# A change to a kernel

A Trainium2 kernel in raw Bass. Each change is traced through the code before it is run; then its result is given, and at the end why.

## The inputs

From the reference program:

~~~python
D_MODEL = 1024
BATCH = 1
SEQ = 1024
DEPTH = 1
EPS = 1e-6
RWKV_HEADS = 8
RWKV_HEAD_DIM = 64
D_RWKV = RWKV_HEADS * RWKV_HEAD_DIM
DECAY_LORA = 64
AAA_LORA = 64
GATE_LORA = 128
LN_X_EPS = 64e-5
MLA_HEADS = 8
QK_NOPE_DIM = 64
QK_ROPE_DIM = 32
QK_HEAD_DIM = QK_NOPE_DIM + QK_ROPE_DIM
V_HEAD_DIM = 64
D_MLA = MLA_HEADS * V_HEAD_DIM
Q_LORA = 256
KV_LORA = 128
ROPE_THETA = 10000.0
Q_BLOCK = 128
RWKV_COLS = 3 * D_RWKV + DECAY_LORA + AAA_LORA + GATE_LORA
MLA_COLS = Q_LORA + KV_LORA + QK_ROPE_DIM
N_BRANCHES = 2
D_IN = RWKV_COLS + MLA_COLS + N_BRANCHES * D_MODEL
D_BRANCH = 512
N_GROUPS = 4
EXPERTS_PER_GROUP = 8
N_EXPERTS = N_GROUPS * EXPERTS_PER_GROUP
TOP_K = 2
D_EXPERT = 256
kernel_name = "hybrid_rwkv7_mla_hmoe_adaln_block"
~~~

The reference program's inputs, by name, type and shape:

~~~text
x: float32 [1, 1024, 1024]
c: float32 [1, 1024]
positions: int32 [1, 1024]
w_ada: float32 [1, 1024, 6144]
b_ada: float32 [1, 6144]
g_norm_mix: float32 [1, 1024]
w_in: float32 [1, 1024, 4256]
mu_shift: float32 [1, 1792]
w0: float32 [1, 512]
w_decay_up: float32 [1, 64, 512]
a0: float32 [1, 512]
w_a_up: float32 [1, 64, 512]
w_g_up: float32 [1, 128, 512]
k_k: float32 [1, 512]
k_a: float32 [1, 512]
r_k: float32 [1, 8, 64]
ln_x_w: float32 [1, 512]
ln_x_b: float32 [1, 512]
g_q_a: float32 [1, 256]
w_uq: float32 [1, 256, 768]
g_kv_a: float32 [1, 128]
w_ukv: float32 [1, 128, 1024]
q_norm: float32 [1, 96]
k_norm: float32 [1, 96]
w_branch: float32 [1, 2, 512, 1024]
w_out: float32 [1, 1024, 1024]
g_norm_ffn: float32 [1, 1024]
w_router_group: float32 [1, 1024, 4]
b_router_group: float32 [1, 4]
w_router_expert: float32 [1, 1024, 32]
b_router_expert: float32 [1, 32]
w_e_gate: float32 [1, 32, 1024, 256]
w_e_up: float32 [1, 32, 1024, 256]
w_e_down: float32 [1, 32, 256, 1024]
~~~

## The kernel

This version passes the check below. Parts that the changes do not touch are left out, as marked.

~~~python
import math
from contextlib import ExitStack, contextmanager
import numpy as np
import concourse.bass as bass
from concourse import mybir
P = 128
D = 1024
SEQ = 1024
KD = D // P
NT = SEQ // P
EPS = 1e-6
HEADS = 8
N = 64
D_RWKV = HEADS * N
CT = D_RWKV // P
RWKV_COLS = 3 * D_RWKV + 64 + 64 + 128
RT = RWKV_COLS // P
# ... lines 18 to 22 left out
NE, NG, EPG, FE = 32, 4, 8, 256
# ... lines 24 to 38 left out
CHUNK = 64
# ... lines 40 to 102 left out
def lay_out(inputs):
    a = {n: np.asarray(v) for n, v in inputs.items()}
    o = dict(a)
    cols = [a[n].reshape(-1, P).T for n in
# ... lines 107 to 112 left out
    o["w_gates"] = tiles(w[:, :, GATE0:])
# ... lines 114 to 132 left out
class Chain:
    def __init__(self, eng, sem, base=0, credit=0):
        self.eng, self.sem, self.base, self.n = eng, sem, base, credit
    def __call__(self, ins):
        self.n += 1
        ins.then_inc(self.sem, 1)
        self.eng.wait_ge(self.sem, self.base + self.n)
def build(nc, x, c, w_ada, b_ada, g_norm_mix, g_norm_ffn, w_decay_up, w_a_up, w_g_up, g_q_a, w_uq, g_kv_a,
          w_ukv, w_out, w_e_gate, w_e_up, w_e_down, pcol, w_rwkv, w_mla, w_gates, w_br, pos, w_router, b_router,
          qk_gain, consts, route, norm_sel, out):
    h_dram = nc.dram_tensor("h_spill", (P, KD * SEQ), f32, kind="Internal").ap()
    mod_dram = nc.dram_tensor("mod_rows", (1, 6 * D), f32, kind="Internal").ap()
# ... lines 145 to 150 stand in the diff
    with ctx:
        def sb(st, name, shape, dt=f32):
            return st.enter_context(nc.sbuf_tensor(name, shape, dt))
        taken = []
        gu_in = [ctx.enter_context(nc.semaphore(f"gu_in{i}")) for i in range(WB)]
# ... lines 156 to 163 stand in the diff
        def alias(name, shape, dt=f32r):
            with ExitStack() as st:
                return sb(st, name, shape, dt)
        def sem(st, name):
            taken.append(st.enter_context(nc.semaphore(name)))
            return taken[-1]
        def sems(st, *names):
            return [sem(st, n) for n in names]
        def slots(st, name, n):
            return [sem(st, f"{name}{i}") for i in range(n)]
# ... lines 174 to 183 left out
        CH = 2 * D // 512
        ps = ctx.enter_context(nc.psum_tensor("ps", [P, 8, 512], f32))
# ... lines 186 to 188 left out
        v_lo7 = alias("v_lo7", [P, CT, SEQ])
        YTM = sb(ctx, "YTM", [P, CT, SEQ])
# ... lines 191 to 224 left out
        class Rows:
# ... lines 226 to 231 left out
            def cols(self, j):
# ... lines 233 to 236 left out
            def load(self, sp, i):
                if i >= self.room:
                    sp.wait_ge(self.mm, i - self.room + 1)
                at = slice(i // KD * self.width, (i // KD + 1) * self.width)
                src = w_ada_v[:, i % KD, self.col:self.col + 2 * D].rearrange("p (j n) -> p j n", j=CH)[:, :, at]
                sp.dma_start(self.wbuf[:, i % self.room], src).then_inc(self.w_in[i % self.room], 16)
            def products(self, pe, i):
# ... lines 244 to 246 left out
                k, at = i % KD, slice(i // KD * self.width, (i // KD + 1) * self.width)
# ... lines 248 to 259 left out
        def high_part(dst, src):
            return nc.scalar.activation(dst, src, ACT.Copy)
        def low_part(dst, src, hi):
            return nc.vector.tensor_tensor(dst, src, hi.bitcast(f32), ALU.subtract)
        def three(out, wt, mov, k, kn):
            nc.tensor.matmul(out, wt[0], mov[0], start=(k == 0), stop=False)
            nc.tensor.matmul(out, wt[0], mov[1], start=False, stop=False)
            return nc.tensor.matmul(out, wt[1], mov[0], start=False, stop=(k == kn - 1))
# ... lines 268 to 417 left out
                    def weights(b, count):
                        act.wait_ge(wr_in[b], count)
                        high_part(wr_h[:, b], wr[:, b]).then_inc(w_hi, 1)
# ... lines 421 to 537 left out
                    def weights(b, count):
                        dve.wait_ge(w_hi, count)
                        low_part(wr_l[:, b], wr[:, b], wr_h[:, b]).then_inc(w_lo, 1)
# ... lines 541 to 892 left out
        with phase() as st:
# ... lines 894 to 944 left out
            with nc.Block() as block:
# ... lines 946 to 1182 left out
                def _(pe):
# ... lines 1184 to 1318 left out
                    def state_inputs(q, part):
                        if part == 0:
                            wait("mp_ev", q, 2)
                        for c_ in range(CT):
                            at = slice(c_ * N, (c_ + 1) * N)
                            for ch, rows in enumerate(CHROWS):
                                for h in (2 * c_, 2 * c_ + 1):
# ... lines 1326 to 1329 left out
                                    else:
                                        m = nc.tensor.matmul(ps[half, AB[ch], at], tok_rows(q, 1, h)[rows],
                                                             tok_rows(q, 2, h)[rows], start=False, stop=False,
                                                             skip_group_check=True)
# ... lines 1334 to 1413 left out
        with phase() as st:
# ... lines 1415 to 1432 left out
            with nc.Block() as block:
                @block.sync
                def _(sp):
# ... lines 1436 to 1440 left out
                    for half in range(2):
                        sp.wait_ge(fin, NT * (half + 1))
                        at = slice(half * 512, (half + 1) * 512)
# ... lines 1444 to 1446 left out
                def _(dve):
                    link = Chain(dve, dch)
                    for t in range(NT):
                        hs = slice(t * HEADS, (t + 1) * HEADS)
# ... lines 1451 to 1466 left out
                    for t in range(NT + 2):
                        if t < NT:
                            hs = slice(t * HEADS, (t + 1) * HEADS)
# ... lines 1470 to 1504 left out
                def _(pe):
                    pe.wait_ge(wg_in, 16)
                    for t in range(NT):
# ... lines 1508 to 1517 left out
                                                 Z(GL)[:, t * P:(t + 1) * P], start=True, stop=True)
                        m.then_inc(gm, 1)
# ... lines 1520 to 1541 stand in the diff
                prob = sb(st, "prob", [P, 2, SEQ])
                pT = sb(st, "pT", [P, 4, NT, P])
                sb(st, "zT_tail", [P, RT * (SEQ + 1) - HEADS * SEQ - 2 * SEQ - 4 * NT * P])
                sb(st, "kT_place6", [P, HEADS, SEQ])
# ... lines 1546 to 1552 stand in the diff
                causalr = sb(st, "causalr", [P, P], f32r)
                nmax = sb(st, "nmax", [P, HEADS * NT])
                rsum = sb(st, "rsum", [P, HEADS * NT])
                split_hi, split_lo, masks, s_mm, nm, e_s, rec, rb, tp_lo, tp_hi, tp_d, tp_a, av, o_ev, o_mul = sems(
                    st, "split_hi", "split_lo", "masks", "s_mm", "nm", "e_s", "rec", "rb", "tp_lo", "tp_hi", "tp_d", "tp_a", "av", "o_ev", "o_mul")
# ... lines 1558 to 1564 left out
                NU = len(units)
                first = [sum(len(v) for v in units[:u]) for u in range(NU + 1)]
# ... lines 1567 to 1573 left out
                index = {pair: m for m, pair in enumerate(pairs)}
                def users(u):
                    return max(index[h // 2, i] for h, i, o in units[u])
                def score(u, i, o):
                    bank = 2 * (u % 2)
                    return ps[:, bank:bank + 2].rearrange("p a n -> p (a n)")[:, o * P:(o + i + 1) * P]
                with nc.Block() as block:
                    @block.sync
                    def _(sp):
                        for p in range(1, HEADS // 2):
                            load_pair(sp, p)
                        gate_weights(sp, 0, 0)
                        for j in range(KD // PIECE):
# ... lines 1587 to 1592 stand in the diff
                            if u % (NU // 4) == 0:
                                pe.wait_ge(pair_in[u // (NU // 4)], 48)
                            if u >= 2:
                                pe.wait_ge(e_s, first[u - 1])
                            for h, i, o in units[u]:
                                q = qT[0:QKD, h, i * P:(i + 1) * P]
                                kT_ = kT[0:QKD, h]
                                at, end = o * P, (o + i) * P
                                while at < end:
                                    to = min(end, (at // 512 + 1) * 512)
                                    nc.tensor.matmul(ps[:, 2 * (u % 2) + at // 512, at % 512:at % 512 + to - at], q,
                                                     kT_[:, at - o * P:to - o * P], start=True, stop=True)
                                    at = to
# ... lines 1606 to 1608 left out
                        def turn(u):
                            pe.wait_ge(e_s, first[u + 1])
                            for half, (done, free) in enumerate(((tp_lo, tp_d), (tp_hi, tp_a))):
                                if u:
                                    pe.wait_ge(free, u)
                                for k in range(4):
                                    at = (4 * half + k) * P
# ... lines 1616 to 1618 left out
                        def values(m):
                            p, i = pairs[m]
                            bank = 6 + m % 2
# ... lines 1622 to 1664 left out
                    def _(act):
                        def exponentials(u):
                            if u >= 2:
                                act.wait_ge(tp_hi, u - 1)
                            for h, i, o in units[u]:
                                n = where[h, i][2]
                                at = 2 * index[h // 2, i] + h % 2
                                act.wait_ge(nm, first[u + 1])
                                nc.scalar.activation(prob[:, u % 2, o * P:(o + i + 1) * P], score(u, i, o), ACT.Exp,
# ... lines 1674 to 1685 stand in the diff
                        nc.scalar.activation(causalr[:], C("causal"), ACT.Copy).then_inc(masks, 1)
                        exponentials(0)
                        for u in range(NU):
# ... lines 1689 to 1691 left out
                            nc.scalar.activation(pT[:, u % 4, 4:].rearrange("p k n -> p (k n)"), ps[:, 5], ACT.Copy)\
# ... lines 1693 to 1695 left out
                            if 0 <= u - SPLIT_AT < len(SPLITS):
                                split_high(u - SPLIT_AT)
                    @block.vector
                    def _(dve):
                        def peaks(u):
                            for h, i, o in units[u]:
                                n = where[h, i][2]
                                dve.wait_ge(s_mm, first[u + 1])
# ... lines 1704 to 1714 left out
                            nc.vector.reciprocal(rsum[:, 2 * m:2 * m + 2], rsum[:, 2 * m:2 * m + 2]).then_inc(rec, 1)
                        def split_low(n):
# ... lines 1717 to 1723 stand in the diff
                            dve.wait_ge(av, m + 1)
                            if m >= 2:
                                dve.wait_ge(o_mul, m - 1)
# ... lines 1727 to 1742 left out
        lg = YTM[:, 3, 0:NT * (NG + NE)].rearrange("p (t n) -> p t n", t=NT)
        xst = ctx.enter_context(ExitStack())
        yr = alias("yr7", [P, NT, D])
        x1 = sb(xst, "x1", [P, NT, D])
        with phase() as st:
            s7 = ExitStack()
            M = alias("M", [P, 2, KD, SEQ])
            G = sb(s7, "G", [P, 2, KD, SEQ])
# ... lines 1751 to 1780 stand in the diff
            block = body.enter_context(nc.Block())
            @block.sync
            def _(sp):
# ... lines 1784 to 1800 stand in the diff
                sp.wait_ge(b_mm, 2 * KD)
                sp.dma_start(x1[:], x[0].rearrange("(t p) d -> p t d", p=P)).then_inc(x_in7, 16)
                sp.wait_ge(mod_out, 16 * 2 * CH)
                sp.dma_start(gt, mod_dram[:, 2 * D:3 * D].broadcast_to([P, D])).then_inc(gt_in, 16)
                sp.dma_start(shf, mod_dram[:, 3 * D:4 * D].broadcast_to([P, D])).then_inc(mods, 16)
                sp.dma_start(scf[:], mod_dram[:, 4 * D:5 * D].broadcast_to([P, D])).then_inc(mods, 16)
                sp.dma_start(wr[:], w_router).then_inc(mods, 16)
                sp.dma_start(br_[:], b_router.broadcast_to([P, NG + NE])).then_inc(mods, 16)
                for t in range(NT - 1):
                    sp.wait_ge(h2_s, t + 1)
# ... lines 1811 to 1855 stand in the diff
                    if u:
                        pe.wait_ge(tr_ev, 2 * u)
                    else:
                        pe.wait_ge(mer, 2 * KD)
# ... lines 1860 to 1864 left out
                def logits(u):
                    pe.wait_ge(tr_ev, 2 * u + 2)
                    if u:
                        pe.wait_ge(lg_s, u)
# ... lines 1869 to 1871 left out
                    m.then_inc(lmm, 1)
                for t in range(NT):
                    if t >= 2:
                        pe.wait_ge(o_ev, t - 1)
                    rows = slice(t * P, (t + 1) * P)
                    for k in range(KD):
                        if t and k == 6:
                            row_transposes(t - 1)
                        if t == 0:
                            pe.wait_ge(m_lo, k + 1)
                            pe.wait_ge(wo_lo, k + 1)
# ... lines 1883 to 1889 stand in the diff
                row_transposes(NT - 1)
                logits(NT - 1)
            @block.scalar
            def _(act):
                def weights(b, count):
                    act.wait_ge(w_in[b], count)
# ... lines 1896 to 1932 stand in the diff
                    for g in range(2):
                        act.wait_ge(tr, 2 * u + g + 1)
                        if u:
                            act.wait_ge(lmm, u)
                        nc.scalar.activation(h2T[:, 4 * g:4 * g + 4].rearrange("p a b -> p (a b)"),
                                             ps[:, 4 + g], ACT.Copy).then_inc(tr_ev, 1)
                for t in range(NT):
                    if t:
                        columns(t - 1)
                    act.wait_ge(o_add, t + 1)
                    nc.scalar.activation(wraw[:, t % 2], x1[:, t], ACT.Square, accum_out=ss[:, t:t + 1])\
                      .then_inc(ssq, 1)
                    act.wait_ge(msq, t + 1)
# ... lines 1946 to 1948 left out
            def _(dve):
                def weights(b, count):
                    dve.wait_ge(w_hi, count)
                    low_part(wl[:, b], wraw[:, b], wh[:, b]).then_inc(w_lo, 1)
# ... lines 1953 to 1973 stand in the diff
                    nc.vector.tensor_tensor(g[0], g[0], g[1], ALU.add).then_inc(m_add, 1)
                def merged(m):
                    dve.wait_ge(m_hi, m + 1)
                    g = [g_[:, bass.ds(m, 1)].rearrange("p a n -> p (a n)") for g_ in (ml, G[:, 0], mh)]
# ... lines 1978 to 1988 stand in the diff
                    out_weights(2 * b)
                    out_weights(2 * b + 1)
                    merged(KD - 2 + b)
                for k in range(CT, KD):
                    out_weights(k)
                dve.wait_ge(gt_in, 16)
                dve.wait_ge(x_in7, 16)
                dve.wait_ge(mods, 64)
                def logits(u):
                    dve.wait_ge(lmm, u + 1)
                    nc.vector.tensor_tensor(lg[:, u], ps[:, 6, 0:NG + NE], br_[:], ALU.add).then_inc(lg_s, 1)
# ... lines 2000 to 2065 left out
            GB = (2, 3)
# ... lines 2067 to 2074 left out
            OVER_W = tuple((NE + b) % WB for b in range(B))
# ... lines 2076 to 2283 left out
                def gates(m, b):
                    act.wait_ge(gmm, m + 1)
                    nc.scalar.activation(sg[:, b], ps[:, GB[b], 0:FE], ACT.Sigmoid).then_inc(sg_s, 1)
# ... lines 2287 to 2310 left out
            def _(dve):
# ... lines 2312 to 2315 left out
                G, E = lg[:, :, 0:NG], lg[:, :, NG:]
# ... lines 2317 to 2454 left out
~~~

## The check

Each version is built for the chip and then run in the instruction-level simulator with its race detector on. The run must end, and the outputs must be finite and agree with the reference within bounds. A version can fail by a data race, a semaphore race, a deadlock, NaN or inf, wrong values, a read of memory that it has not written, or a refusal by the build. The simulator fills memory that was never written with NaN and refuses most reads of bytes that still belong to an earlier tile. The race detector takes semaphore waits and drains, with what follows from them, as order. Queue order serves between TensorE's matmuls and transposes, except in the row-tile case below; on another engine it does not order a compute instruction's write after an earlier compute instruction's read, whatever the distance. It also counts as data races, when nothing orders them, two engines on one PSUM bank and 32-partition quadrant, reads included; two matmuls from different row tiles of one tiling mode into one bank and quadrant; and two Pool instructions in which different Q7 cores both read or both write the same 16 partitions, the cores being counted from each operand's start partition. A wait on an engine's compute instruction covers its earlier compute instructions. Most reads of SBUF or PSUM bytes last written under another tensor's name are refused, padding included.

## Change 1, to the kernel above

~~~diff
--- before.py
+++ after.py
@@ -145,6 +145,7 @@
     qk_dram = nc.dram_tensor("qk_cols", (QKD, 2 * HEADS * SEQ), f32, kind="Internal").ap()
     v_dram = nc.dram_tensor("value_rows", (P, NT * D_RWKV), f32, kind="Internal").ap()
     yr_dram = nc.dram_tensor("rwkv_rows", (P, CT * SEQ), f32, kind="Internal").ap()
+    yv_dram = nc.dram_tensor("latent_rows", (P, CT * SEQ), f32, kind="Internal").ap()
     h2_dram = nc.dram_tensor("h2_rows", (SEQ, D), f32, kind="Internal").ap()
     y_dram = nc.dram_tensor("expert_rows", (2 * SEQ, D), f32, kind="Internal").ap()
     ctx = ExitStack()
@@ -156,8 +157,10 @@
         dn_in = [ctx.enter_context(nc.semaphore(f"dn_in{i}")) for i in range(WB)]
         xg_in = [ctx.enter_context(nc.semaphore(f"xg_in{i}")) for i in range(XSLOTS)]
         r_in = [ctx.enter_context(nc.semaphore(f"r_in{i}")) for i in range(2 * NT)]
-        w_in7 = [ctx.enter_context(nc.semaphore(f"w_in7{i}")) for i in range(2)]
+        w_in7 = [[ctx.enter_context(nc.semaphore(f"w_in7{s_}{i}")) for i in range(2)] for s_ in range(2)]
         h_in7 = [ctx.enter_context(nc.semaphore(f"h_in7{i}")) for i in range(KD // PIECE)]
+        v_in7 = [ctx.enter_context(nc.semaphore(f"v_in7{i}")) for i in range(CT)]
+        v_kept = ctx.enter_context(nc.semaphore("v_kept"))
         mod_out = ctx.enter_context(nc.semaphore("mod_out"))
         y_out4 = ctx.enter_context(nc.semaphore("y_out4"))
         pair_in = [ctx.enter_context(nc.semaphore(f"pair_in{i}")) for i in range(HEADS // 2)]
@@ -1520,22 +1523,26 @@
                         rows2.products(pe, t)
         zst.close()
         with ExitStack() as st:
-            sb(st, "x1_place", [P, NT, D])
-            sb(st, "G_place", [P, 2, KD, SEQ])
+            tr12 = alias("tr12", [P, 2, 2, CT, 512])
+            tf12 = sb(st, "tf12", [P, 2, 2, CT, 512])
+            raw7 = sb(st, "raw7", [P, 2, KD, SEQ])
             hs = alias("hs", [P, 2, KD, SEQ])
             hraw = sb(st, "hraw", [P, 2, KD, SEQ])
-            wh = alias("wh7", [P, 2, 1024])
-            sb(st, "gt7_place", [P, 2, 1024])
-            wl = alias("wl7", [P, 2, 1024])
-            wraw = sb(st, "wraw7", [P, 2, 1024])
+            small_r = alias("small_r", [P, 5, 512])
+            small = sb(st, "small7", [P, 5, 512])
+            wlow = alias("wlow7", [P, 2, 2, 1024])
+            wraws = sb(st, "wraws7", [P, 2, 2, 1024])
+        tr3, tf3 = (v.rearrange("p c s -> p (c s)").rearrange("p (a c n) -> p a c n", a=2, c=CT) for v in (v_lo7[:], YTM[:]))
+        wh0 = small_r[:, 3:5].rearrange("p k n -> p (k n)")
+        wl, wraw = wlow[:, 0], wraws[:, 0]
+        wh = small_r[:, 0:4].rearrange("p (b k) n -> p b (k n)", b=2)
         hh, hl = hs[:, 0], hs[:, 1]
         KLATE = 3
-        SPLITS = [None, None] + list(range(KLATE, KD))
+        SPLITS = [None] + list(range(KLATE, KD))
         SPLIT_AT = 24
         h_pieces = h_dram.rearrange("p (k s) -> p k s", k=KD)
         def gate_weights(sp, i, br):
-            src = w_gates[bass.ds(i + br * KD, 1)].rearrange("a p k n -> (a p) (k n)")
-            sp.dma_start(wraw[:, br], src).then_inc(w_in7[br], 16)
+            sp.dma_start(wraws[:, i % 2, br], w_gates[i + br * KD].rearrange("p k n -> p (k n)")).then_inc(w_in7[i % 2][br], 16)
         with ExitStack():
             with phase() as st:
                 sb(st, "qT_place", [P, HEADS, SEQ])
@@ -1546,7 +1553,7 @@
                 sb(st, "vv_place6", [P, NT, HEADS, N])
                 sb(st, "yT_place", [P, CT, SEQ])
                 sb(st, "row_place", [P, 512])
-                sb(st, "prefetch_place", [P, 45056 - RT * (SEQ + 1) - HEADS * SEQ - NT * D_RWKV - CT * SEQ - 512])
+                sb(st, "prefetch_place", [P, 40960 - RT * (SEQ + 1) - HEADS * SEQ - NT * D_RWKV - CT * SEQ - 512])
                 ob = sb(st, "ob", [P, 2, 2 * P])
                 rbc = sb(st, "rbc", [P, 2, 2, N])
                 identr = sb(st, "identr", [P, P], f32r)
@@ -1587,6 +1594,11 @@
                             rows = slice(PIECE * j, PIECE * (j + 1))
                             sp.dma_start(hraw[:, 1, rows], h_pieces[:, rows]).then_inc(h_in7[j], 16)
                         gate_weights(sp, 0, 1)
+                        for br in range(2):
+                            gate_weights(sp, 1, br)
+                        for p in range(HEADS // 2):
+                            sp.wait_ge(o_mul, NT * (p + 1))
+                            sp.dma_start(yv_dram[:, p * SEQ:(p + 1) * SEQ], YTM[:, p]).then_inc(v_kept, 16)
                     @block.tensor
                     def _(pe):
                         def scores(u):
@@ -1674,12 +1686,12 @@
                                                      bias=nmax[:, n:n + 1], accum_out=rsum[:, at:at + 1]).then_inc(e_s, 1)
                         def split_high(n):
                             k = SPLITS[n]
+                            act.wait_ge(y_out4, 32)
+                            act.wait_ge(mod_out, 16 * 2 * CH)
                             if k is None:
-                                act.wait_ge(w_in7[n], 16)
-                                high_part(wh[:, n], wraw[:, n]).then_inc(split_hi, 1)
+                                act.wait_ge(w_in7[0][n], 16)
+                                high_part(wh0, wraw[:, n]).then_inc(split_hi, 1)
                             else:
-                                act.wait_ge(y_out4, 32)
-                                act.wait_ge(mod_out, 16 * 2 * CH)
                                 act.wait_ge(h_in7[k // PIECE], 16)
                                 high_part(hh[:, k], hraw[:, 1, k]).then_inc(split_hi, 1)
                         nc.scalar.activation(identr[:], C("ident"), ACT.Copy).then_inc(masks, 1)
@@ -1717,7 +1729,7 @@
                             k = SPLITS[n]
                             dve.wait_ge(split_hi, n + 1)
                             if k is None:
-                                low_part(wl[:, n], wraw[:, n], wh[:, n]).then_inc(split_lo, 1)
+                                low_part(wl[:, n], wraw[:, n], wh0).then_inc(split_lo, 1)
                             else:
                                 low_part(hl[:, k], hraw[:, 1, k], hh[:, k]).then_inc(split_lo, 1)
                         def out_rows(m):
@@ -1751,30 +1763,68 @@
             sb(s7, "hraw_place", [P, 2, KD, SEQ])
             gt7 = sb(s7, "gt7", [P, 2, 1024])
             gt = gt7[:, 0]
-            sb(s7, "wraw7_place", [P, 2, 1024])
             shf = gt7[:, 1]
-            scf = sb(s7, "scf", [P, D])
-            h2T = sb(s7, "h2T", [P, KD, P])
             wr = sb(s7, "wr8", [P, KD, NG + NE])
             br_ = sb(s7, "br8", [P, NG + NE])
             ss = sb(s7, "ss8", [P, NT])
+            sb(s7, "small_rest", [P, 512 - (KD + 1) * (NG + NE) - NT])
+            sb(s7, "wraw7_place", [P, 2, 1024])
+            scf = sb(s7, "scf", [P, D])
+            h2T = sb(s7, "h2T", [P, KD, P])
             h2 = YTM[:, 0:3]
             yl, yh = yr[:, 0:CT], yr[:, CT:2 * CT]
             ml, mh = M[:, 0], M[:, 1]
-            vh = hs[:, 0, 0:CT]
             wo_l = hs[:, 1]
+            wh1 = M[:, 0, KD - 1]
+            def vh(k):
+                return hs[:, 0, k::CT, 0:512]
             def wo_h(k):
-                return hs[:, 0, (k + CT) % KD]
-            y_in, wo_in, gt_in, x_in7, w_hi, w_lo, h_hi, h_lo, y_hi, y_lo, v_hi, v_lo, g_mm, g_ev, b_mm, mer, m_add, \
+                a = 512 if k < CT else 0
+                return hs[:, 0, 2 * (k % CT):2 * (k % CT) + 2, a:a + 512]
+            def in_halves(ap):
+                return ap.rearrange("p (a n) -> p a n", a=2)
+            wo_in, gt_in, x_in7, w_hi, w_lo, h_hi, h_lo, y_hi, y_lo, v_hi, v_lo, g_mm, g_ev, b_mm, mer, m_add, \
                 m_hi, m_lo, wo_hi, wo_lo, o_mm, o_ev, o_add, mods, ssq, msq, root, h2_s, h2_mid, tr, tr_ev, lmm, lg_s, \
-                inv = sems(
-                    st, "y_in7", "wo_in", "gt_in7", "x_in7", "w_hi", "w_lo", "h_hi", "h_lo", "y_hi", "y_lo", "v_hi",
+                inv, t_sum, t_hi, t_lo, s_sum, ev_a, g_add = sems(
+                    st, "wo_in", "gt_in7", "x_in7", "w_hi", "w_lo", "h_hi", "h_lo", "y_hi", "y_lo", "v_hi",
                     "v_lo", "g_mm", "g_ev", "b_mm", "mer", "m_add", "m_hi", "m_lo", "wo_hi", "wo_lo", "o_mm",
-                    "o_ev7", "o_add", "mods", "ssq8", "msq", "root8", "h2_s", "h2_mid", "tr8", "tr_ev8", "lmm", "lg_s", "inv8")
+                    "o_ev7", "o_add", "mods", "ssq8", "msq", "root8", "h2_s", "h2_mid", "tr8", "tr_ev8", "lmm", "lg_s", "inv8", "t_sum", "t_hi",
+                    "t_lo", "s_sum", "ev_a", "g_add")
+            raw_in = slots(st, "raw_in7", 2)
+            y_in = slots(st, "y_in7", CT)
             h2_out = slots(st, "h2_out", 3)
             h2_v = h2_dram.rearrange("(t p) d -> t p d", p=P)
-            w_in, h_in = w_in7, h_in7
-            N_GATES = 2 * KD
+            w_in = w_in7[0]
+            A11, A12, A21, A22 = ((br, slice(h * 512, h * 512 + 512)) for br in range(2) for h in range(2))
+            S2, S3, S4 = range(3)
+            RAW = (slice(2, 2 + CT), slice(2, 2 + CT))
+            h11, h12, h21, h22 = (raw7[:, half, RAW[half], n * 512:(n + 1) * 512] for half in range(2) for n in range(2))
+            T1, T2, T3 = tf12[:, 0], tf12[:, 1], tf3
+            FACTORS = (A11, A21, S2, A12, S3, S4, A22)
+            P1, P5, P6, P2, P7, P3, P4 = range(7)
+            BANK = (0, 2, 0, 1, 0, 3, 0)
+            SUM3, SUM1, SUM2, SUM4 = range(1, 5)
+            def number(i, j):
+                return 7 * (i - 1) + j
+            def done(i, j):
+                return 3 + number(i, j)
+            def evacuated(i):
+                return 2 + 3 * i
+            def quadrant(hi, k0, n):
+                return hs[:, 1 - hi, k0:k0 + CT, n * 512:(n + 1) * 512]
+            def factor(i, j, low=False):
+                f = FACTORS[j]
+                if j in (P6, P7, P3):
+                    return (small_r if low else small)[:, f]
+                return (wlow if low else wraws)[:, i % 2, f[0], f[1]]
+            def factor_hi(i, j):
+                return small_r[:, 3 + number(i, j) % 2]
+            def moving(j):
+                if j in (P5, P6, P7):
+                    t_ = {P5: tr12[:, 0], P6: tr12[:, 1], P7: tr3}[j]
+                    return t_[:, 1], t_[:, 0]
+                k0, n = {P1: (0, 0), P2: (CT, 0), P3: (CT, 1), P4: (0, 1)}[j]
+                return quadrant(True, k0, n), quadrant(False, k0, n)
             def flat(ap):
                 return ap.rearrange("p a n -> p (a n)")
             body = ExitStack()
@@ -1784,17 +1834,28 @@
                 def branch_weights(i, b):
                     src = w_br[bass.ds(i, 1)].rearrange("a p b k n -> (a p) (b k n)")
                     sp.dma_start(wraw[:, b], src).then_inc(w_in[b], 16)
+                for half in range(2):
+                    sp.dma_start(raw7[:, half, RAW[half]], h_pieces[:, half * CT:(half + 1) * CT]).then_inc(raw_in[half], 16)
+                for i in range(2, KD):
+                    sp.wait_ge(g_mm, 2 if i == 2 else done(i - 2, P4))
+                    for br in range(2):
+                        gate_weights(sp, i, br)
+                sp.wait_ge(g_mm, done(KD - 2, P4))
+                for b in range(2):
+                    branch_weights(b, b)
                 sp.wait_ge(y_out4, 32)
-                sp.dma_start(flat(x1[:, 0:CT]), yr_dram).then_inc(y_in, 16)
-                with sp.Fori(0, KD - 1) as i:
-                    for br in range(2):
-                        sp.wait_ge(g_mm, 2 * i + (br + 1))
-                        gate_weights(sp, i + 1, br)
+                sp.wait_ge(g_mm, done(KD - 1, P5))
+                for k in range(CT):
+                    sp.dma_start(x1[:, k], yr_dram[:, k * SEQ:(k + 1) * SEQ]).then_inc(y_in[k], 16)
+                sp.wait_ge(g_mm, done(KD - 1, P7))
+                for k in range(CT):
+                    sp.dma_start(YTM[:, k], yv_dram[:, k * SEQ:(k + 1) * SEQ]).then_inc(v_in7[k], 16)
+                sp.wait_ge(g_mm, done(KD - 1, P4))
+                sp.dma_start(hraw[:, 1], w_out[0].rearrange("(k p) n -> p k n", p=P)).then_inc(wo_in, 16)
                 for b in range(2):
-                    sp.wait_ge(g_mm, N_GATES - 1 + b)
-                    branch_weights(b, b)
-                sp.dma_start(hraw[:, 1], w_out[0].rearrange("(k p) n -> p k n", p=P)).then_inc(wo_in, 16)
-                with sp.Fori(0, KD // 2 - 1) as i:
+                    sp.wait_ge(b_mm, 3 + b)
+                    branch_weights(2 + b, b)
+                with sp.Fori(1, KD // 2 - 1) as i:
                     for b in range(2):
                         sp.wait_ge(b_mm, 4 * i + (2 * b + 2))
                         branch_weights(2 * i + (2 + b), b)
@@ -1811,45 +1872,67 @@
                     sp.dma_start(h2_v[t], h2[:, t % 3]).then_inc(h2_out[t % 3], 16)
             @block.tensor
             def _(pe):
-                def gate_tile(i, br, first):
-                    if not first:
-                        pe.wait_ge(w_lo, 2 * i + (br - 1))
-                        pe.wait_ge(g_ev, 2 * i + (br - 1))
+                def whole_gate(br):
                     for j, k in enumerate([*range(KLATE, KD), *range(KLATE)]):
-                        if first and br == 0 and k < KLATE:
+                        if br == 0 and k < KLATE:
                             pe.wait_ge(h_lo, k + 1)
+                        if br and j == 0:
+                            pe.wait_ge(w_lo, 1)
                         cols = slice(k * P, (k + 1) * P)
                         for n in range(2):
                             at = slice(n * 512, (n + 1) * 512)
-                            m = three(ps[:, 4 * br + n], (wh[:, br, cols], wl[:, br, cols]),
+                            m = three(ps[:, 2 * br + n], ((wh0, wh1)[br][:, cols], wl[:, br, cols]),
                                       (hh[:, k, at], hl[:, k, at]), j, KD)
                     m.then_inc(g_mm, 1)
+                def product(i, j):
+                    pe.wait_ge(w_lo, number(i, j) + 2)
+                    if i == 1 and j in (P5, P6, P7, P4):
+                        pe.wait_ge(t_lo, (P5, P6, P7, P4).index(j) + 1)
+                    if j == P1 and i >= 2:
+                        pe.wait_ge(g_ev, evacuated(i - 2))
+                    if j in (P6, P7, P4):
+                        pe.wait_ge(ev_a, 3 * (i - 1) + (P6, P7, P4).index(j) + 1)
+                    hi, lo = factor_hi(i, j), factor(i, j, True)
+                    mov_hi, mov_lo = moving(j)
+                    out_t = ps[:, 4 * (i % 2) + BANK[j]]
+                    fresh = j in (P1, P5, P2, P3)
+                    for k in range(CT):
+                        cols = slice(k * P, (k + 1) * P)
+                        nc.tensor.matmul(out_t, hi[:, cols], mov_hi[:, k], start=(fresh and k == 0), stop=False,
+                                         skip_group_check=True)
+                        nc.tensor.matmul(out_t, hi[:, cols], mov_lo[:, k], start=False, stop=False,
+                                         skip_group_check=True)
+                        m = nc.tensor.matmul(out_t, lo[:, cols], mov_hi[:, k], start=False, stop=(k == CT - 1),
+                                             skip_group_check=True)
+                    m.then_inc(g_mm, 1)
                 for br in range(2):
-                    gate_tile(0, br, True)
-                with pe.Fori(1, KD) as i:
-                    for br in range(2):
-                        gate_tile(i, br, False)
-                def branch_tile(i, b, first):
-                    pe.wait_ge(w_lo, 2 * i + (b - 1 + N_GATES))
-                    for br, mov in enumerate(((yh, yl), (vh, v_lo7))):
-                        if first:
-                            pe.wait_ge(v_lo if br else y_lo, 1)
-                            if br == 0:
-                                pe.wait_ge(g_ev, N_GATES - 1 + b)
-                        else:
-                            pe.wait_ge(mer, 4 * i + (2 * b + br - 3))
-                        for n in range(2):
-                            at = slice(n * 512, (n + 1) * 512)
-                            for k in range(CT):
-                                cols = slice((br * CT + k) * P, (br * CT + k + 1) * P)
-                                m = three(ps[:, 4 * b + 2 * br + n], (wh[:, b, cols], wl[:, b, cols]),
-                                          (mov[0][:, k, at], mov[1][:, k, at]), k, CT)
-                        m.then_inc(b_mm, 1)
-                for b in range(2):
-                    branch_tile(0, b, True)
+                    whole_gate(br)
+                for i in range(1, KD):
+                    for j in range(7):
+                        product(i, j)
+                def branch_part(i, b, br):
+                    mov = ((yh, yl), (None, v_lo7))[br]
+                    for n in range(2):
+                        at = slice(n * 512, (n + 1) * 512)
+                        for k in range(CT):
+                            cols = slice((br * CT + k) * P, (br * CT + k + 1) * P)
+                            high = vh(k)[:, n] if br else mov[0][:, k, at]
+                            m = three(ps[:, 4 * b + 2 * br + n], (wh[:, b, cols], wl[:, b, cols]), (high, mov[1][:, k, at]),
+                                      k, CT)
+                    m.then_inc(b_mm, 1)
+                for br in range(2):
+                    pe.wait_ge(v_lo if br else y_lo, CT)
+                    for b in range(2):
+                        if br == 0:
+                            pe.wait_ge(w_lo, b + 2 + 7 * (KD - 1))
+                            pe.wait_ge(g_ev, evacuated(KD - 2 + b))
+                        branch_part(0, b, br)
                 with pe.Fori(1, KD // 2) as i:
                     for b in range(2):
-                        branch_tile(i, b, False)
+                        pe.wait_ge(w_lo, 2 * i + (b + 2 + 7 * (KD - 1)))
+                        for br in range(2):
+                            pe.wait_ge(mer, 4 * i + (2 * b + br - 3))
+                            branch_part(i, b, br)
                 pe.wait_ge(mer, 2 * KD - 2)
                 def row_transposes(u):
                     pe.wait_ge(h2_s, u + 1)
@@ -1883,7 +1966,7 @@
                         for n in range(2):
                             at = slice(n * 512, (n + 1) * 512)
                             m = three(ps[:, 2 * (t % 2) + n], (mh[:, k, rows], ml[:, k, rows]),
-                                      (wo_h(k)[:, at], wo_l[:, k, at]), k, KD)
+                                      (wo_h(k)[:, n], wo_l[:, k, at]), k, KD)
                     m.then_inc(o_mm, 1)
                     if t:
                         logits(t - 1)
@@ -1896,37 +1979,98 @@
                     high_part(wh[:, b], wraw[:, b]).then_inc(w_hi, 1)
                 for k in range(KLATE):
                     high_part(hh[:, k], hraw[:, 1, k]).then_inc(h_hi, 1)
-                act.wait_ge(y_in, 16)
-                high_part(yh, x1[:, 0:CT]).then_inc(y_hi, 1)
-                def gate(i, br):
-                    act.wait_ge(g_mm, 2 * i + (br + 1))
-                    out_t = G[:, br, bass.ds(i, 1)].rearrange("p a n -> p (a n)")
-                    nc.scalar.activation(out_t, flat(ps[:, 4 * br:4 * br + 2]), ACT.Sigmoid).then_inc(g_ev, 1)
-                with act.Fori(0, KD - 1) as i:
-                    for br in range(2):
-                        gate(i, br)
-                        weights(br, i * 16 + 32)
-                for br in range(2):
-                    gate(KD - 1, br)
-                    if br:
-                        high_part(vh, YTM[:]).then_inc(v_hi, 1)
-                    weights(br, KD * 16 + 16)
+                def factor_high(i, j):
+                    act.wait_ge(g_mm, max(1, 1 + number(i, j)))
+                    sums = {P5: SUM1, P6: SUM2, P7: SUM3, P3: SUM4}
+                    if j in sums:
+                        act.wait_ge(s_sum, 4 * (i - 1) + sums[j])
+                    else:
+                        act.wait_ge(w_in7[i % 2][FACTORS[j][0]], 16 * (i // 2 + 1))
+                    high_part(factor_hi(i, j), factor(i, j)).then_inc(w_hi, 1)
+                act.wait_ge(w_in[1], 16)
+                high_part(wh1, wraw[:, 1]).then_inc(w_hi, 1)
+                def sum_high(n):
+                    act.wait_ge(t_sum, (1, 2, 4, 3)[n])
+                    if n == 3:
+                        act.wait_ge(g_mm, 2)
+                    dst, src = ((tr12[:, 0, 1], T1[:, 0]), (tr12[:, 1, 1], T2[:, 0]), (tr3[:, 1], T3[:, 0]),
+                                (quadrant(True, 0, 1), h21))[n]
+                    high_part(dst, src).then_inc(t_hi, 1)
+                def whole_gate(br):
+                    act.wait_ge(g_mm, br + 1)
+                    nc.scalar.activation(G[:, br, 0], flat(ps[:, 2 * br:2 * br + 2]), ACT.Sigmoid).then_inc(g_ev, 1)
+                def kept(i, n):
+                    if i == 2 and n == 0:
+                        act.wait_ge(t_lo, 4)
+                    act.wait_ge(g_mm, done(i, (P1, P6, P7)[n]))
+                    dst = (G[:, 0, i, 0:512], G[:, 0, i, 512:], G[:, 1, i, 512:])[n]
+                    nc.scalar.activation(dst, ps[:, 4 * (i % 2)], ACT.Copy).then_inc(ev_a, 1)
+                def second_gate(i):
+                    act.wait_ge(g_add, 4 * (i - 1) + 3)
+                    nc.scalar.activation(G[:, 1, i, 512:], G[:, 1, i, 512:], ACT.Sigmoid).then_inc(g_ev, 1)
+                def gates(i):
+                    act.wait_ge(g_add, 4 * i)
+                    nc.scalar.activation(G[:, 0, i], G[:, 0, i], ACT.Sigmoid).then_inc(g_ev, 1)
+                    act.wait_ge(g_mm, done(i, P4))
+                    nc.scalar.activation(G[:, 1, i, 0:512], ps[:, 4 * (i % 2)], ACT.Sigmoid).then_inc(g_ev, 1)
+                def y_high(k):
+                    act.wait_ge(y_in[k], 16)
+                    act.wait_ge(g_mm, done(KD - 1, P6))
+                    high_part(yh[:, k], x1[:, k]).then_inc(y_hi, 1)
+                def v_high(k):
+                    act.wait_ge(v_in7[k], 16)
+                    high_part(vh(k), in_halves(YTM[:, k])).then_inc(v_hi, 1)
+                for n in range(2):
+                    sum_high(n)
+                whole_gate(0)
+                for j in (P1, P5):
+                    factor_high(1, j)
+                whole_gate(1)
+                sum_high(2)
+                for i in range(1, KD):
+                    last = i == KD - 1
+                    if i > 1:
+                        factor_high(i, P5)
+                        gates(i - 1)
+                    kept(i, 0)
+                    factor_high(i, P6)
+                    factor_high(i, P2)
+                    if i == 1:
+                        sum_high(3)
+                    kept(i, 1)
+                    factor_high(i, P7)
+                    factor_high(i, P3)
+                    if last:
+                        y_high(0)
+                        y_high(1)
+                    kept(i, 2)
+                    factor_high(i, P4)
+                    if last:
+                        y_high(2)
+                        y_high(3)
+                        weights(0, KD * 8 + 16)
+                    else:
+                        factor_high(i + 1, P1)
+                    second_gate(i)
+                gates(KD - 1)
+                weights(1, KD * 8 + 16)
+                for k in range(CT):
+                    v_high(k)
                 def merged(i):
                     act.wait_ge(m_add, i + 1)
                     src, dst = (g[:, bass.ds(i, 1)].rearrange("p a n -> p (a n)") for g in (G[:, 0], mh))
                     high_part(dst, src).then_inc(m_hi, 1)
                 with act.Fori(0, KD // 2 - 1) as i:
                     for b in range(2):
-                        weights(b, i * 16 + (KD * 16 + 32))
+                        weights(b, i * 16 + (KD * 8 + 32))
                         merged(2 * i + b)
                 def out_weights(k):
-                    high_part(wo_h(k), hraw[:, 1, k]).then_inc(wo_hi, 1)
+                    high_part(wo_h(k), in_halves(hraw[:, 1, k])).then_inc(wo_hi, 1)
                 act.wait_ge(wo_in, 16)
                 for b in range(2):
                     out_weights(2 * b)
                     out_weights(2 * b + 1)
                     merged(KD - 2 + b)
-                act.wait_ge(b_mm, 2 * KD)
                 for k in range(CT, KD):
                     out_weights(k)
                 def columns(u):
@@ -1953,21 +2097,102 @@
                 for k in range(KLATE):
                     dve.wait_ge(h_hi, k + 1)
                     low_part(hl[:, k], hraw[:, 1, k], hh[:, k]).then_inc(h_lo, 1)
-                dve.wait_ge(y_hi, 1)
-                low_part(yl, x1[:, 0:CT], yh).then_inc(y_lo, 1)
-                with dve.Fori(0, KD - 1) as i:
-                    for br in range(2):
-                        weights(br, 2 * i + (br + 1))
-                weights(0, N_GATES - 1)
-                dve.wait_ge(v_hi, 1)
-                low_part(v_lo7[:], YTM[:], vh).then_inc(v_lo, 1)
-                weights(1, N_GATES)
-                def merge(i, b):
+                dve.wait_ge(w_hi, 1)
+                low_part(wl[:, 1], wraw[:, 1], wh1).then_inc(w_lo, 1)
+                def sums(i, which):
+                    a11, a12, a21, a22 = (wraws[:, i % 2, br, at] for br, at in (A11, A12, A21, A22))
+                    base = 4 * (i - 1)
+                    if which == SUM3:
+                        for br in range(2):
+                            dve.wait_ge(w_in7[i % 2][br], 16 * (i // 2 + 1))
+                        if i > 1:
+                            dve.wait_ge(g_mm, done(i - 1, P7))
+                        m = nc.vector.tensor_tensor(small[:, S3], a11, a21, ALU.subtract)
+                    elif which == SUM1:
+                        m = nc.vector.tensor_tensor(a21, a21, a22, ALU.add)
+                    elif which == SUM2:
+                        dve.wait_ge(s_sum, base + SUM3)
+                        m = nc.vector.tensor_tensor(small[:, S2], a22, small[:, S3], ALU.subtract)
+                    else:
+                        dve.wait_ge(s_sum, base + SUM2)
+                        if i > 1:
+                            dve.wait_ge(g_mm, done(i - 1, P3))
+                        m = nc.vector.tensor_tensor(small[:, S4], a12, small[:, S2], ALU.subtract)
+                    m.then_inc(s_sum, 1)
+                def factor_low(i, j):
+                    dve.wait_ge(w_hi, number(i, j) + 2)
+                    low_part(factor(i, j, True), factor(i, j), factor_hi(i, j)).then_inc(w_lo, 1)
+                def sum_low(n):
+                    dve.wait_ge(t_hi, n + 1)
+                    dst, src, hi = ((tr12[:, 0, 0], T1[:, 0], tr12[:, 0, 1]), (tr12[:, 1, 0], T2[:, 0], tr12[:, 1, 1]),
+                                    (tr3[:, 0], T3[:, 0], tr3[:, 1]), (quadrant(False, 0, 1), h21, quadrant(True, 0, 1)))[n]
+                    low_part(dst, src, hi).then_inc(t_lo, 1)
+                def add(i, n):
+                    c11, c12, c22 = G[:, 0, i, 0:512], G[:, 0, i, 512:], G[:, 1, i, 512:]
+                    dst, prod, held, bank = ((c12, P5, 2, 2), (c11, P2, 1, 1), (c22, P5, 3, 2), (c12, P3, 2, 3))[n]
+                    dve.wait_ge(ev_a, 3 * (i - 1) + held)
+                    dve.wait_ge(g_mm, done(i, prod))
+                    if n == 3:
+                        dve.wait_ge(g_add, 4 * (i - 1) + 1)
+                    nc.vector.tensor_tensor(dst, dst, ps[:, 4 * (i % 2) + bank], ALU.add).then_inc(g_add, 1)
+                def y_low(k):
+                    dve.wait_ge(y_hi, k + 1)
+                    low_part(yl[:, k], x1[:, k], yh[:, k]).then_inc(y_lo, 1)
+                def v_low(k):
+                    dve.wait_ge(v_hi, k + 1)
+                    low_part(in_halves(v_lo7[:, k]), in_halves(YTM[:, k]), vh(k)).then_inc(v_lo, 1)
+                for which in (SUM3, SUM1, SUM2, SUM4):
+                    sums(1, which)
+                dve.wait_ge(raw_in[0], 16)
+                nc.vector.tensor_tensor(T1[:, 0], h12, h11, ALU.subtract).then_inc(t_sum, 1)
+                dve.wait_ge(raw_in[1], 16)
+                dve.wait_ge(t_sum, 1)
+                nc.vector.tensor_tensor(T2[:, 0], h22, T1[:, 0], ALU.subtract).then_inc(t_sum, 1)
+                sum_low(0)
+                for j in (P1, P5):
+                    factor_low(1, j)
+                dve.wait_ge(t_sum, 2)
+                nc.vector.tensor_tensor(h21, h21, T2[:, 0], ALU.subtract).then_inc(t_sum, 1)
+                sum_low(1)
+                dve.wait_ge(v_kept, 16 * CT)
+                nc.vector.tensor_tensor(T3[:, 0], h22, h12, ALU.subtract).then_inc(t_sum, 1)
+                sum_low(2)
+                for i in range(1, KD):
+                    last = i == KD - 1
+                    if i > 1:
+                        factor_low(i, P5)
+                    factor_low(i, P6)
+                    factor_low(i, P2)
+                    if i == 1:
+                        sum_low(3)
+                    add(i, 0)
+                    factor_low(i, P7)
+                    add(i, 1)
+                    factor_low(i, P3)
+                    if last:
+                        y_low(0)
+                        y_low(1)
+                    factor_low(i, P4)
+                    add(i, 2)
+                    if last:
+                        y_low(2)
+                        y_low(3)
+                        weights(0, 7 * (KD - 1) + 2)
+                    else:
+                        for which in (SUM3, SUM1, SUM2):
+                            sums(i + 1, which)
+                        factor_low(i + 1, P1)
+                        sums(i + 1, SUM4)
+                    add(i, 3)
+                weights(1, 7 * (KD - 1) + 3)
+                for k in range(CT):
+                    v_low(k)
+                def merge(i, b, ready=None):
                     m = 2 * i + b
                     g = [G[:, br, bass.ds(m, 1)].rearrange("p a n -> p (a n)") for br in range(2)]
                     for br in range(2):
-                        dve.wait_ge(g_ev, N_GATES)
-                        dve.wait_ge(b_mm, 2 * m + (br + 1))
+                        dve.wait_ge(g_ev, evacuated(KD - 1))
+                        dve.wait_ge(b_mm, ready[br] if ready else 2 * m + (br + 1))
                         nc.vector.tensor_tensor(g[br], g[br], flat(ps[:, 4 * b + 2 * br:4 * b + 2 * br + 2]),
                                                 ALU.mult).then_inc(mer, 1)
                     dve.wait_ge(mer, 2 * m + 2)
@@ -1978,11 +2203,15 @@
                     low_part(*g).then_inc(m_lo, 1)
                 def out_weights(k):
                     dve.wait_ge(wo_hi, k + 1)
-                    low_part(wo_l[:, k], hraw[:, 1, k], wo_h(k)).then_inc(wo_lo, 1)
-                with dve.Fori(0, KD // 2 - 1) as i:
+                    low_part(in_halves(wo_l[:, k]), in_halves(hraw[:, 1, k]), wo_h(k)).then_inc(wo_lo, 1)
+                for b in range(2):
+                    merge(0, b, (1 + b, 3 + b))
+                    weights(b, b + 7 * (KD - 1) + 4)
+                    merged(b)
+                with dve.Fori(1, KD // 2 - 1) as i:
                     for b in range(2):
                         merge(i, b)
-                        weights(b, 2 * i + (b + N_GATES + 1))
+                        weights(b, 2 * i + (b + 7 * (KD - 1) + 4))
                         merged(2 * i + b)
                 for b in range(2):
                     merge(KD // 2 - 1, b)
~~~

### Trace

1. Hunks in order.
- H1: new DRAM tensor `yv_dram`.
- H2: `w_in7` becomes 2×2; new `v_in7[CT]` and `v_kept`.
- H3: new layout `tr12/tf12`, `raw7`, `hs/hraw`, `small_r/small`, `wlow/wraws`; views `tr3/tf3` over `v_lo7/YTM`, `wh0`, `wh`; `SPLITS` has one `None`; `gate_weights` uses slot `i % 2`.
- H4: `prefetch_place` 45056 → 40960.
- H5: SP prefetches tile 1 weights and spills `YTM` to `yv_dram`.
- H6, H7: `split_high/low` use `wh0`; the `y_out4` and `mod_out` waits are hoisted.
- H8: phase 7 layout, `wh1`, `vh(k)`, `wo_h(k)`, semaphores, index helpers.
- H9: SP loads reordered.
- H10: PE `whole_gate`, seven `product`s per tile, `branch_part`.
- H11: `wo_h(k)[:, n]`.
- H12: ACT schedule; `act.wait_ge(b_mm, 2 * KD)` removed.
- H13, H14: DVE sums, adds, merges.

2. Layout, in floats per partition from the common base. `tf12` 0–8192, `raw7` 8192–24576, `hraw` 24576–40960, `small` 40960–43520, `wraws` 43520–47616. The old total was 8192+16384+16384+2048+2048 = 45056; growth is 10 KiB, and the base is left out, so the sum cannot be closed. In phase 7: `x1` 0–8192, `G` 8192–24576, `gt7` 40960–43008, `wr/br_/ss/small_rest` 43008 to about 43520, `wraw7_place` to about 45568, `scf` and `h2T` to about 47616 (over `wraws[:, 1]`). In phase 6, `ob`, `rbc`, `identr`, `causalr`, `nmax`, `rsum` now start at about 40960: 512+256+128+128+128 = 1152 floats, ending at about 42112. `wh0 = small_r[:, 3:5]` is 42496–43520, so they are disjoint.

3. Arithmetic. S3=a11−a21, S1=a21+a22, S2=a22−S3=S1−a11, S4=a12−S2. T1=h12−h11, T2=h22−T1, T3=h22−h12, h21 becomes h21−T2. c11=P1+P2. The bank 0 copy after P6 is P1+P6, so c12=P1+P6+P5+P3. c22=P1+P6+P7+P5. c21=P1+P6+P7+a22·(h21−T2). These match the Winograd form. Only P1 has `start` on bank 0, and P5, P2, P3 use other banks, so the written-bits stay set for P6, P7, P4.

4. Counters. `g_mm` is 2 after the whole gates, and product (i,j) gives 3+number = `done`. `w_lo` is 1 after `wh1`, so factor (i,j) gives number+2, matching PE. The last factor gives 48+2 = 50; `weights(0)` makes 51 = 7·7+2, and `weights(1)` 52. `g_ev`: 2, then three per tile, so `evacuated(i)` = 2+3i is reached at the end of `gates(i)`. `w_in7[0][b]`: tiles 0, 2, 4, 6 give 64, the first branch load 80 = KD·8+16, the next 96 = KD·8+32. All agree.

5. Can the sums read `wraws` against ACT or the DMA? SUM1 writes `a21` in place after SUM3 read it, both on DVE. SUM3 is `tensor_tensor(small[:, S3], a11, a21, ...)`, a read of `a21`. SUM1 is `tensor_tensor(a21, a21, a22, ALU.add)`, a write of `a21`. The SUM1 branch is:
`elif which == SUM1: m = nc.vector.tensor_tensor(a21, a21, a22, ALU.add)`
It has no `wait_ge`. The SUM2 branch has `dve.wait_ge(s_sum, base + SUM3)`, but that comes after SUM1 is issued. The call order is `for which in (SUM3, SUM1, SUM2, SUM4): sums(1, which)`, so the two are adjacent with nothing between them. SUM3's own waits (`w_in7`, `g_mm`) precede SUM3 and say nothing about its completion.

6. Test against the rules. The check states that on an engine other than TensorE queue order does not order a write after an earlier read, whatever the distance. The bytes are the same: `A21` is `(1, slice(0, 512))`, so both use `wraws[:, 1, 1, 0:512]` for i=1. No semaphore wait or drain joins SUM3's `then_inc(s_sum, 1)` to SUM1. This is an unordered write after read, present on every schedule, for i=1 and again for every i+1 in the loop, where `(SUM3, SUM1, SUM2)` are also adjacent. It is a data race among the first DVE instructions of phase 7.

7. What is met earlier, in phase 6? The spill waits `o_mul ≥ NT*(p+1)` before reading `YTM[:, p]`; the order of `pairs` and the `o_mul` increments are left out. The new load into `wraws[:, 1]` (45568–47616) lies above the old top of 45056; whether earlier phases used that range is left out. The slot 0 loads move to 43520–45568, and the prior tenants there are not printed. `split_high(0)` waits `w_in7[0][0] ≥ 16`, which one DMA fills. No printed line shows a fault here.

8. Name check at the start of phase 7. `whole_gate(0)` reads `wh0` under `small_r`, written under that name in phase 6. `wl[:, 0]` is written under `wlow` over `wraws`, the same aliasing `low_part` performs in place. `wh1 = M[:, 0, 7]` is base 8192+7168 = 15360..16384. `raw7[:, 0, 2:6]` is 10240–14336 and `raw7[:, 1, 2:6]` is 18432–22528, both disjoint from it. `h11..h22` are read under `raw7` after the `raw_in` waits. Nothing unwritten is read.

9. `G` writes over `raw7`. `G[:, br, 0]` and `G[:, br, 1]` are rows 0–1, outside RAW. `kept(2, 0)` waits `t_lo ≥ 4`, which follows `sum_low(3)` and covers the earlier DVE reads of `raw7`. `G[:, 0, 7]` over `wh1` is written after `g_mm ≥ done(7, P1)`. Both close.

10. Other DVE neighbours. `h21 = h21 − T2` waits `t_sum ≥ 2`. T3's write over `YTM` waits `v_kept ≥ 64`, the full count of four DMAs. `factor_low(i, P1)` overwrites `a11` after `w_hi`; ACT's `factor_high(1, P1)` follows `sum_high(0)`, whose `t_sum ≥ 1` covers the earlier sums for i=1. For i+1, `factor_high(i+1, P1)` waits only `g_mm` and `w_in7`, but the SUM2 wait on `s_sum` precedes `factor_low(i+1, P1)` and covers SUM3's read. `factor_low(i, P4)` overwrites `a22` after SUM4's wait on SUM2. These close, which shows the author guarded this pattern elsewhere and not at SUM1.

11. PSUM reads. `add(i, 1)` reads bank 1 while ACT reads bank 0; the banks differ. P6, P7, P4 wait `ev_a` before writing bank 0. P5 of tile i+2 follows `evacuated(i)`, which implies `g_add ≥ 4i`. At i=2, `evacuated(0)` = 2 frees banks 0–3. No conflict appears.

12. Removed `b_mm` wait. `wo_h(k)` for k≥4 uses columns 0:512 of `hs[:, 0]`, where `vh` lives. Before it, ACT's `merged(KD-1)` waits `m_add ≥ 8`, which follows DVE's wait `b_mm ≥ 2·7+2 = 16`. The order survives. For k<4 the columns are 512:1024, last read by the products, long finished.

13. Deadlock? PE (1,P5) needs `t_lo ≥ 1`; DVE gives it before `factor_low(1, P1)`, and ACT's `sum_high(0..1)` need only `t_sum ≥ 2`, issued before `sum_low(0)`. `sum_high(2)` needs `t_sum ≥ 4`, reached after `factor_low(1, P5)`, whose ACT part comes earlier. No cycle shows in the first trips.

14. Weighing. The space total and the phase 6 prefetch rest on lines left out and are only possible faults. The SUM3 read of `a21` followed by the unwaited SUM1 write is certain on every schedule and comes before any later fault in phase 7. The forecast is a data race on `wraws[:, 1, 1, 0:512]`.

Verdict before the run: it fails with a data race (chance of passing: 7 in 100).

### Result

The version passed the check. It also gave the right result on a Trainium2 chip.

## Why change 1 passed

A near version failed with a semaphore race:

~~~text
SemaphoreRace: Activation (I-9956) waits for semaphore $129 w_in70 >= 16, which can be met by SP (I-8497) (incremented it to 16) and also by SP (I-8503) (incremented it to 32): on hardware the wait may pass after either.
~~~

From that version to this one (the hunks that bear on the fault; 3 others are left out):

~~~diff
--- before.py
+++ after.py
@@ -158,5 +158,5 @@
         xg_in = [ctx.enter_context(nc.semaphore(f"xg_in{i}")) for i in range(XSLOTS)]
         r_in = [ctx.enter_context(nc.semaphore(f"r_in{i}")) for i in range(2 * NT)]
-        w_in7 = [ctx.enter_context(nc.semaphore(f"w_in7{i}")) for i in range(2)]
+        w_in7 = [[ctx.enter_context(nc.semaphore(f"w_in7{s_}{i}")) for i in range(2)] for s_ in range(2)]
         h_in7 = [ctx.enter_context(nc.semaphore(f"h_in7{i}")) for i in range(KD // PIECE)]
         v_in7 = [ctx.enter_context(nc.semaphore(f"v_in7{i}")) for i in range(CT)]
@@ -1543,5 +1543,5 @@
         h_pieces = h_dram.rearrange("p (k s) -> p k s", k=KD)
         def gate_weights(sp, i, br):
-            sp.dma_start(wraws[:, i % 2, br], w_gates[i + br * KD].rearrange("p k n -> p (k n)")).then_inc(w_in7[br], 16)
+            sp.dma_start(wraws[:, i % 2, br], w_gates[i + br * KD].rearrange("p k n -> p (k n)")).then_inc(w_in7[i % 2][br], 16)
         with ExitStack():
             with phase() as st:
@@ -1690,5 +1690,5 @@
                             act.wait_ge(mod_out, 16 * 2 * CH)
                             if k is None:
-                                act.wait_ge(w_in7[n], 16)
+                                act.wait_ge(w_in7[0][n], 16)
                                 high_part(wh0, wraw[:, n]).then_inc(split_hi, 1)
                             else:
@@ -1986,6 +1986,7 @@
                         act.wait_ge(s_sum, 4 * (i - 1) + sums[j])
                     else:
-                        act.wait_ge(w_in[FACTORS[j][0]], 16 * (i + 1))
+                        act.wait_ge(w_in7[i % 2][FACTORS[j][0]], 16 * (i // 2 + 1))
                     high_part(factor_hi(i, j), factor(i, j)).then_inc(w_hi, 1)
+                act.wait_ge(w_in[1], 16)
                 high_part(wh1, wraw[:, 1]).then_inc(w_hi, 1)
                 def sum_high(n):
@@ -2104,5 +2105,5 @@
                     if which == SUM3:
                         for br in range(2):
-                            dve.wait_ge(w_in[br], 16 * (i + 1))
+                            dve.wait_ge(w_in7[i % 2][br], 16 * (i // 2 + 1))
                         if i > 1:
                             dve.wait_ge(g_mm, done(i - 1, P7))
~~~

The weak place is the prefetch: SP issues `gate_weights(sp, 0, 0)`, `gate_weights(sp, 0, 1)` and `gate_weights(sp, 1, br)` with no wait between them, so two loads per branch are in flight. The line that keeps it right is `.then_inc(w_in7[i % 2][br], 16)`. Each slot and branch has its own semaphore, and the next load onto it waits `sp.wait_ge(g_mm, 2 if i == 2 else done(i - 2, P4))`, which follows the consumers' waits; after tile 6 the next loads onto `w_in7[0]` are the branch weights, behind `sp.wait_ge(g_mm, done(KD - 2, P4))`. So `16 * (i // 2 + 1)` has one possible source.

The near version used `.then_inc(w_in7[br], 16)`. Tiles 0 and 1 of branch 0 both raised `w_in70`: likely I-8497 and I-8503, with I-9956 likely `act.wait_ge(w_in7[n], 16)` in `split_high`. The rule comes from the message and from the Trainium skill, "DMA: Bandwidth & Descriptors": with two DMAs in flight on one semaphore, the later one's early engine completions can fill the count, and the page's remedy is one semaphore per in-flight slot.

The pair SUM3, SUM1 has no wait and was not reported, although the check's wording on a write after a read suggests it should be. SUM1 reads `a21` itself before writing it, behind SUM3 in a FIFO queue, which may be why it was not reported; the check states no such exception. No run isolates this.

The trace in hindsight. Step 6 went wrong in taking its "unordered write after read, present on every schedule" for a race that the check reports. The bytes and the missing wait were read correctly; the pair stands in the passing version. The step assumed that the check's sentence covers `tensor_tensor(a21, a21, a22, ALU.add)`, without weighing that `a21` is also that instruction's input. "Certain" in step 14 rested on that assumption and was unsupported.

The pairs of step 10 do close as traced, but the step is unsupported in "the author guarded this pattern elsewhere". The waits `s_sum ≥ base + SUM3`, `base + SUM2` and `t_sum ≥ 2` each precede a read of a fresh result (`small[:, S3]`, `small[:, S2]`, `T2`), a different hazard. The counts of steps 4 and 8 hold on recount, those of step 2 to within a few floats. Step 7 touched the real risk in one clause, "which one DMA fills".

To carry over. When a change adds a second prefetch slot, check for each wait that every increment of its semaphore which it does not count is ordered after the wait or after the increments that it counts; here a semaphore for each slot and branch, with the next load onto it behind the consumers' waits, gives that. An in-place VectorE update directly behind a VectorE read of the same bytes went unreported here and gave the right result on the chip, so weigh such a pair as a doubt and not as a certain race.
